# A change to a kernel

A Trainium2 kernel in raw Bass. Each change is traced through the code before it is run; then its result is given, and at the end why.

## The inputs

From the reference program:

~~~python
D_MODEL = 1024
BATCH = 1
SEQ = 1024
DEPTH = 1
CHUNK = 64
HEAD_DIM = 64
D_MIX = D_MODEL
DA = 3 * D_MIX // 8
DC = D_MIX // 4
DB = D_MIX - DA - DC
HA = DA // HEAD_DIM
HB = DB // HEAD_DIM
CONV_K = 4
LORA_W = 64
LORA_A = 64
LORA_G = 128
LORA_V = 32
RWKV_SIZES = (DB, DB, DB, LORA_W, LORA_A, LORA_G)
RWKV_COLS = sum(RWKV_SIZES)
S5_GC = 16
S5_G = DC // S5_GC
S5_P = 64
IN_SIZES = (DA, DA, DA, HA, HA, RWKV_COLS, DC)
IN_COLS = sum(IN_SIZES)
N_GROUPS = 4
EXPERTS_PER_GROUP = 8
N_EXPERTS = N_GROUPS * EXPERTS_PER_GROUP
TOP_K = 2
D_EXPERT = D_MODEL // 2
ROW_BLOCK = 128
NORM_EPS = 1e-6
HEAD_NORM_EPS = 1e-5
RWKV_GN_EPS = 64e-5
L2_EPS = 1e-12
IN_SPLITS = [int(s) for s in np.cumsum(IN_SIZES)[:-1]]
RWKV_SPLITS = [int(s) for s in np.cumsum(RWKV_SIZES)[:-1]]
kernel_name = 'hybrid_mlstm_rwkv7_s5_hmoe_adaln'
~~~

The reference program's inputs, by name, type and shape:

~~~text
x: float32 [1, 1024, 1024]
c: float32 [1, 1024]
ada_w: float32 [1, 1024, 6144]
ada_b: float32 [1, 6144]
norm_mix: float32 [1, 1024]
norm_ffn: float32 [1, 1024]
norm_final: float32 [1024]
w_in: float32 [1, 1024, 2828]
w_out: float32 [1, 1024, 1024]
mlstm_conv_w: float32 [1, 4, 384]
mlstm_conv_b: float32 [1, 384]
mlstm_w_q: float32 [1, 6, 64, 64]
mlstm_w_k: float32 [1, 6, 64, 64]
mlstm_b_i: float32 [1, 6]
mlstm_b_f: float32 [1, 6]
mlstm_norm_w: float32 [1, 384]
rwkv_mu: float32 [1, 1408]
rwkv_w0: float32 [1, 384]
rwkv_w_up: float32 [1, 64, 384]
rwkv_a0: float32 [1, 384]
rwkv_a_up: float32 [1, 64, 384]
rwkv_g_up: float32 [1, 128, 384]
rwkv_k_k: float32 [1, 384]
rwkv_k_a: float32 [1, 384]
rwkv_r_k: float32 [1, 6, 64]
rwkv_ln_w: float32 [1, 384]
rwkv_ln_b: float32 [1, 384]
rwkv_v0: float32 [0, 384]
rwkv_v_dn: float32 [0, 384, 32]
rwkv_v_up: float32 [0, 32, 384]
s5_a_re: float32 [1, 16, 64]
s5_a_im: float32 [1, 16, 64]
s5_log_dt: float32 [1, 16]
s5_b_re: float32 [1, 16, 64, 16]
s5_b_im: float32 [1, 16, 64, 16]
s5_c_re: float32 [1, 16, 16, 64]
s5_c_im: float32 [1, 16, 16, 64]
s5_d: float32 [1, 256]
s5_glu_w: float32 [1, 256, 256]
s5_glu_b: float32 [1, 256]
moe_w_rg: float32 [1, 1024, 4]
moe_b_rg: float32 [1, 4]
moe_w_re: float32 [1, 1024, 32]
moe_b_re: float32 [1, 32]
moe_w1: float32 [1, 32, 1024, 512]
moe_w3: float32 [1, 32, 1024, 512]
moe_w2: float32 [1, 32, 512, 1024]
~~~

## The kernel

This version passes the check below. Parts that the changes do not touch are left out, as marked.

~~~python
from contextlib import ExitStack, contextmanager
import numpy as np
import concourse.bass as bass
from concourse import mybir
F32 = mybir.dt.float32
I32 = mybir.dt.int32
ALU = mybir.AluOpType
ACT = mybir.ActivationFunctionType
AX = mybir.AxisListType
P = 128
D = 1024
S = 1024
KT = D // P
NT = S // P
# ... lines 15 to 25 left out
NG, EPG, NE = 4, 8, 32
DE = 512
UT = 32
UPB = (3, 2)
UPR = sum(UPB)
ROWS = UT * UPR
HALF_E = (NE - 2) // 2
MAX_EXTRA = 23
NV = 2 + HALF_E + MAX_EXTRA
NBLK = 2 * (HALF_E + MAX_EXTRA)
ROUTE_COLS = 2 * P + NG + NE + ROWS + NV + 2 * NT + (NE - 2) + NBLK + 1
# ... lines 37 to 42 stand in the diff
PB_AT = W13_STEP - 3 * (1 + S)
BIG = 1.0e30
NORM_EPS, HEAD_EPS, GN_EPS = 1e-6, 1e-5, 64e-5
RWKV_DECAY = -0.5 * float(np.exp(-0.5))
COLS = {}
# ... lines 48 to 55 left out
class Chain:
    def __init__(self, eng, sem):
        self.eng, self.sem, self.n = eng, sem, 0
    def add(self, ins):
        ins.then_inc(self.sem, 1)
        self.n += 1
    def sync(self):
        if self.n:
            self.eng.wait_ge(self.sem, self.n)
    def link(self, ins):
        self.add(ins)
        self.sync()
@contextmanager
def phase_semaphores(nc):
    taken = []
    def sem(name):
        taken.append(nc.alloc_semaphore(name))
        return taken[-1]
    yield sem
    nc.clear_and_free_semaphores(taken)
    nc.all_engine_barrier()
# ... lines 77 to 87 left out
def phase_norm1(nc, t, io):
    ps, hT = t["ps"], t["hT"]
    with ExitStack() as ctx:
        sb = lambda n, s, d=F32: ctx.enter_context(nc.sbuf_tensor(n, s, d))
        sem = ctx.enter_context(phase_semaphores(nc))
# ... lines 93 to 97 left out
        ss = sb("n1_ss", [P, NT])
# ... lines 99 to 102 left out
        sums_ready, var_ready, root_ready = sem("n1_sums"), sem("n1_var"), sem("n1_root")
        h_ready, tr_done, tr_taken = sem("n1_h_ready"), sem("n1_tr_done"), sem("n1_tr_taken")
        row_done, row_taken = sem("n1_row_done"), sem("n1_row_taken")
        mod_done, mod_ready, dve_c = sem("n1_mod_done"), sem("n1_mod_ready"), sem("n1_dve")
# ... lines 107 to 110 left out
        with nc.Block() as block:
            @block.sync
            def _(sp):
                sp.dma_start(t["cols"][:, :], io["cols"]).then_inc(const_in, 16)
                sp.dma_start(t["ident"][:, :], io["ident"]).then_inc(const_in, 16)
                for n in range(4):
                    sp.dma_start(xs[:, 2 * n:2 * n + 2, :], x[:, 2 * n:2 * n + 2, :]).then_inc(x_in[n], 16)
                for n in BY_HALF:
                    sp.dma_start(w[:, n, :, :], ada[:, :, n * 512:(n + 1) * 512]).then_inc(w_in[n], 16)
                for b in range(2):
                    load_w_in(sp, io, t, b)
            @block.gpsimd
            def _(pool):
                nc.gpsimd.memset(t["cond"][:, :, :], 0.0).then_inc(padded, 1)
                nc.gpsimd.memset(t["ones"][:, :], 1.0).then_inc(padded, 1)
            @block.scalar
            def _(act):
# ... lines 128 to 131 left out
                def take(i):
                    for half in range(2):
                        g = 2 * i + half
                        act.wait_ge(tr_done, g + 1)
                        A(hT[:, 4 * half:4 * half + 4, i * P:(i + 1) * P],
                          ps[4 + g % 4][:, :].rearrange("p (k n) -> p k n", k=4), ACT.Copy).then_inc(tr_taken, 1)
                for n in range(4):
                    act.wait_ge(x_in[n], 16)
                    for i in (2 * n, 2 * n + 1):
                        if i:
                            act.wait_ge(sums_ready, i)
                        A(junk[:, :], xs[:, i, :], ACT.Square, accum_out=ss[:, i:i + 1]).then_inc(sums_ready, 1)
                    act.wait_ge(var_ready, n + 1)
                    A(rstd[:, 2 * n:2 * n + 2], ss[:, 2 * n:2 * n + 2], ACT.Sqrt).then_inc(root_ready, 1)
# ... lines 146 to 156 left out
            def _(dve):
# ... lines 158 to 162 left out
                for n in range(4):
                    pair = slice(2 * n, 2 * n + 2)
                    dve.wait_ge(sums_ready, 2 * n + 2)
                    V.tensor_scalar(ss[:, pair], ss[:, pair], 1.0 / D, NORM_EPS, ALU.mult, ALU.add).then_inc(var_ready, 1)
# ... lines 167 to 217 left out
def phase_a(nc, t, io):
    ps = t["ps"]
    with ExitStack() as ctx:
        sb = lambda n, s, d=F32: ctx.enter_context(nc.sbuf_tensor(n, s, d))
        sem = ctx.enter_context(phase_semaphores(nc))
        ring = t["ring"]
# ... lines 224 to 252 left out
        x_ready, y_done, y_taken = sem("pa_x_ready"), sem("pa_y_done"), sem("pa_y_taken")
        yt_done, yt_taken, dve_c = sem("pa_yt_done"), sem("pa_yt_taken"), sem("pa_dve")
# ... lines 255 to 259 left out
        with nc.Block() as block:
            @block.sync
            def _(sp):
                sp.dma_start(braw[:, :, :, :], io["s5_bc"]).then_inc(small_in, 16)
                sp.dma_start(gluw[:, :, :], io["glu_w"].rearrange("o (k p) n -> p (o k) n", p=P)).then_inc(small_in, 16)
                sp.wait_ge(u_done, J5)
                load_w_in(sp, io, t, 2)
                sp.wait_ge(proj_done, 2 * tiles_to(1))
                load_w_in(sp, io, t, 3)
                sp.wait_ge(k_ready, 1)
                sp.wait_ge(pads, 3)
                for j in range(J5):
                    sp.dma_start(tz[j * GC:(j + 1) * GC, :, j * GC:], kt[:, :, 0:P - j * GC]).then_inc(tz_in, 16)
                for b in (4, 5):
                    sp.wait_ge(proj_done, 2 * tiles_to(b - 2))
                    load_w_in(sp, io, t, b)
            @block.gpsimd
            def _(pool):
                nc.gpsimd.memset(t["pB"][:, :, 0:1], 0.0).then_inc(pads, 1)
                nc.gpsimd.memset(xb[:, :, :, 0:1], 0.0).then_inc(pads, 1)
                nc.gpsimd.memset(tz[:, :, :], 0.0).then_inc(pads, 1)
            @block.scalar
            def _(act):
# ... lines 283 to 289 left out
                for j in range(J5):
                    act.wait_ge(u_done, j + 1)
                    A(um[:, :, j, :], ps[j % 2][:, 0:DC].rearrange("p (g c) -> p g c", g=G5), ACT.Copy).then_inc(u_taken, 1)
                for b in range(4):
                    act.wait_ge(us_done, b + 1)
                    A(us[:, 4 * b:4 * b + 4, :].rearrange("p g m -> p (g m)"), ps[2 + b][:, :], ACT.Copy).then_inc(us_taken, 1)
                for mt in range(len(tiles)):
                    for half in range(2):
                        g = 2 * mt + half
                        act.wait_ge(proj_done, g + 1)
                        A(t["pB"][:, mt, 1 + half * 512:1 + (half + 1) * 512], ps[g % 2][:, :], ACT.Copy).then_inc(proj_taken, 1)
# ... lines 301 to 338 left out
            def _(dve):
# ... lines 340 to 441 left out
                diag = tmp[0:GC, 0, 0:G5 * GC].rearrange("p (g c) -> p g c", g=G5)
# ... lines 443 to 476 left out
            def _(pe):
                mm, tr, ident = nc.tensor.matmul, nc.tensor.transpose, t["ident"][:, :]
# ... lines 479 to 564 left out
def phase_b(nc, t, io):
    ps = t["ps"]
    pB, at, bt, bonus, ec = t["pB"], t["a_til"], t["b_hat"], t["bonus"], t["chunk_decay"]
    with ExitStack() as ctx:
        sb = lambda n, s, d=F32: ctx.enter_context(nc.sbuf_tensor(n, s, d, side="right"))
        sem = ctx.enter_context(phase_semaphores(nc))
        ring = t["ring"]
# ... lines 572 to 582 left out
        kk_ready, sq_ready, ss_done, ss_taken, root = (sem("pb_kk"), sem("pb_sq"), sem("pb_ss_done"),
                                                       sem("pb_ss_taken"), sem("pb_root"))
        rk_ready, bon_done, bon_taken, q_free = sem("pb_rk"), sem("pb_bon_done"), sem("pb_bon_taken"), sem("pb_q_free")
        dve_c = sem("pb_dve")
# ... lines 587 to 589 left out
        with nc.Block() as block:
            @block.sync
            def _(sp):
                load_w_in(sp, io, t, 6)
                sp.dma_start(lora[:, :], io["lora"]).then_inc(small_in, 16)
                sp.dma_start(cst[:, :], io["rwkv_cst"]).then_inc(small_in, 16)
                sp.wait_ge(proj_done, n_cm)
                load_w_in(sp, io, t, 7)
            @block.gpsimd
            def _(pool):
                nc.gpsimd.memset(blank[:, :], 0.0).then_inc(blank_ready, 1)
                nc.gpsimd.memset(t["qk"][:, :, 0:CONV_K - 1], 0.0)
                nc.gpsimd.memset(t["seg64"][:, :], 1.0).then_inc(seg_ready, 1)
                pool.wait_ge(seg_ready, 1)
                nc.gpsimd.memset(t["seg64"][:, 0::HD], 0.0).then_inc(seg_ready, 1)
# ... lines 605 to 708 left out
            def _(pe):
# ... lines 710 to 741 left out
                def ss(q):
# ... lines 743 to 764 left out
def phase_c(nc, t, io):
    ps = t["ps"]
    pB, at, bt = t["pB"], t["a_til"], t["b_hat"]
    with ExitStack() as ctx:
        sb = lambda n, s, d=F32: ctx.enter_context(nc.sbuf_tensor(n, s, d, side="right"))
        sem = ctx.enter_context(phase_semaphores(nc))
# ... lines 771 to 805 left out
        var_ready, root = sem("pc_var"), sem("pc_root")
        o_ready, ot_done, ot_taken = sem("pc_o_ready"), sem("pc_ot_done"), sem("pc_ot_taken")
        ada_in, ada_used, mod_taken = [sem("pc_ada_in0"), sem("pc_ada_in1")], sem("pc_ada_used"), sem("pc_mod_taken")
        row_ready, cols_done = sem("pc_ada_row_ready"), sem("pc_ada_cols")
        dve_c, pool_c = sem("pc_dve"), sem("pc_pool")
# ... lines 811 to 816 left out
        sum_bank = lambda h: ps[h]
# ... lines 818 to 826 left out
        with nc.Block() as block:
            @block.sync
            def _(sp):
                sp.dma_start(msk[:, :], io["rwkv_masks"]).then_inc(small_in, 16)
                sp.dma_start(rows[:, :, :], io["rows_rwkv"].rearrange("p (a n) -> p a n", a=2)).then_inc(small_in, 16)
                sp.dma_start(gup[:, :], io["g_up"]).then_inc(small_in, 16)
                weights = io["ada_w"].rearrange("o (k p) n -> p (o k) n", p=P)
                for b in range(NB):
                    if b >= 2:
                        sp.wait_ge(ada_used, b - 1)
                    c0 = 2 * D + b * 256
                    sp.dma_start(ada[:, b % 2, :, :], weights[:, :, c0:c0 + 256]).then_inc(ada_in[b % 2], 16)
                sp.dma_start(t["pd_cst"][:, :], io["mlstm_cst"]).then_inc(t["pd_small_in"], 16)
                sp.dma_start(t["pd_wqk"][:, :, :, :], io["wqk"]).then_inc(t["pd_small_in"], 16)
                sp.dma_start(t["pd_nw"][:, :], io["rows_mlstm"]).then_inc(t["pd_small_in"], 16)
            @block.gpsimd
            def _(pool):
                nc.gpsimd.memset(st[:, :, :], 0.0).then_inc(zeroed, 1)
                ch = Chain(pool, pool_c)
                G = nc.gpsimd
                qk = t["qk"]
                for q in range(QA):
                    for b in reversed(range(S // CB)):
                        x = lambda j: qk[:, q, b * CB + j:b * CB + j + CB]
                        cw = lambda j: col(t, "conv_w", q * CONV_K + j)
                        ch.link(G.tensor_scalar(cv[:, 0, :], x(0), cw(0), col(t, "conv_b", q), ALU.mult, ALU.add))
                        for j in range(1, CONV_K):
                            ch.link(G.tensor_scalar(cv[:, 1, :], x(j), cw(j), None, ALU.mult))
                            o_ = x(CONV_K - 1) if j == CONV_K - 1 else cv[:, 0, :]
                            ch.link(G.tensor_tensor(o_, cv[:, 0, :], cv[:, 1, :], ALU.add))
# ... lines 857 to 981 left out
                def add(i, s, h):
                    hs = slice(3 * h, 3 * h + 3)
                    if s == 1:
                        dve.wait_ge(x_init, i + 1)
                    else:
                        dve.wait_ge(added[h], NAD * i + AD[s])
                    dve.wait_ge(st_done[h], NST * i + s + 1)
                    V.tensor_tensor(X[:, i % 2, hs, :], X[:, i % 2, hs, :], heads3(sum_bank(h)), ALU.add
                                    ).then_inc(added[h], 1)
# ... lines 991 to 1023 left out
                    ch.add(V.tensor_copy(id2[chunk_rows[c], :], t["ident"][chunk_rows[c], chunk_rows[c]]))
# ... lines 1025 to 1073 left out
            def _(pe):
                mm, tr = nc.tensor.matmul, nc.tensor.transpose
# ... lines 1076 to 1270 left out
def phase_d(nc, t, io):
    ps = t["ps"]
# ... lines 1273 to 1278 left out
    with ExitStack() as ctx:
        sb = lambda n, s, d=F32: ctx.enter_context(nc.sbuf_tensor(n, s, d, side="right"))
        sem = ctx.enter_context(phase_semaphores(nc))
# ... lines 1282 to 1313 left out
        var_ready, root, y_late = sem("pd_var"), sem("pd_root"), sem("pd_y_late")
        o_ready, mean_ready, dev_ready, sq_ready, factor_ready = (sem("pd_o"), sem("pd_mean"), sem("pd_dev"), sem("pd_sq"),
                                                                  sem("pd_factor"))
        dve_c, pool_c = sem("pd_dve"), sem("pd_pool")
# ... lines 1318 to 1331 left out
        LAST_PARTS = range(LOOP_PARTS[-1][-1] + 1, 2 * NT)
# ... lines 1333 to 1340 left out
        with nc.Block() as block:
            @block.sync
            def _(sp):
                sp.dma_start(w_part, io["w_out"].rearrange("o (k p) n -> p (o k) n", p=P)[:, 6:KT, :]).then_inc(parts_at, 16)
                sp.wait_ge(mod_row, 1)
                sp.dma_start(io["mod_rows"], mrow[:, :]).then_inc(mod_out, 16)
                sp.wait_ge(mod_out, 16)
                row_of = lambda lo, hi: io["mod_rows"][lo:hi, :].rearrange("(o r) n -> o (r n)", o=1)
                for a in range(3):
                    sp.dma_start(t["mod2"][:, a, :], row_of(a * KT, a * KT + KT).broadcast_to([P, D])).then_inc(mod_in, 16)
                for g in range(4):
                    sp.dma_start(t["gate2"][UT * g:UT * g + UT, :],
                                 row_of(3 * KT + 2 * g, 3 * KT + 2 * g + 2).broadcast_to([UT, D // 4])).then_inc(mod_in, 16)
                sp.wait_ge(m_ready, 1)
                sp.dma_start(m_rows, M[:, :]).then_inc(m_out, 16)
                sp.wait_ge(m_out, 16)
                for i in range(NT):
                    src = m_rows[i * HA:(i + 1) * HA, :].rearrange("(o h) n -> o (h n)", o=1).broadcast_to([P, HA * P])
                    if i >= 4:
                        sp.wait_ge(e_ready, HA * (i - 3))
                    sp.dma_start(Mb[:, i % 4, :, :].rearrange("p h n -> p (h n)"), src).then_inc(mb_in[i], 16)
                sp.dma_start(t["wout_lo"][:, :, :], io["w_out"].rearrange("o (k p) n -> p (o k) n", p=P)[:, 0:3, :]
                             ).then_inc(t["wout_lo_in"], 16)
                sp.wait_ge(mod_in, 112)
# ... lines 1365 to 1405 left out
            def _(act):
# ... lines 1407 to 1468 left out
                late = list(LAST_PARTS)
# ... lines 1470 to 1474 left out
            def _(dve):
# ... lines 1476 to 1533 left out
                def variance(g):
                    m = mom[:, 2, tiles(g), :]
                    ch.sync()
                    V.tensor_scalar(m, m, 4.0 * HEAD_EPS, None, ALU.add).then_inc(var_ready, 1)
                def factor(g):
                    n = tiles(g)
                    dve.wait_ge(root, g + 1)
                    ch.link(V.reciprocal(mom[:, 3, n, :], mom[:, 2, n, :]))
                    V.tensor_tensor(mom[:, 3, n, :], mom[:, 3, n, :], mom[:, 0, n, :], ALU.mult).then_inc(factor_ready, 1)
                def output(i):
# ... lines 1544 to 1548 left out
                    dve.wait_ge(o_ready, 1)
# ... lines 1550 to 1592 left out
                V.scalar_tensor_tensor(ov, ov, 1.0, nw[:, :].unsqueeze(1).broadcast_to([P, NT, DA]), ALU.add, ALU.mult
                                       ).then_inc(o_ready, 1)
# ... lines 1595 to 1619 left out
            def _(pe):
                mm, tr = nc.tensor.matmul, nc.tensor.transpose
                ident = t["ident"]
# ... lines 1623 to 1695 left out
                tr(ps[7][0:4 * KT, 0:P], t["mod_cols"][:, :], ident[:, :]).then_inc(mod_turned, 1)
# ... lines 1697 to 1709 left out
                mm(ps[1][0:G, P:P + NT], pair_rows, mp[:, 0:NT], start=True, stop=True).then_inc(mp_done, 1)
# ... lines 1711 to 1739 left out
                late = list(LAST_PARTS)
# ... lines 1741 to 1763 left out
def load_w2(eng, io, t, u, expert):
    eng.dma_start(w2_slot(t, u), io["moe_w2"][bass.ds(expert, 1), :, :].rearrange("e p n -> (e p) n")).then_inc(t["w2_in"][u], 16)
def gather_rows(pool, io, t, u, lo, n, index, landed):
    pool.indirect_dma_start(out=t["xg"][lo:lo + n, u, :], out_offset=None, in_=io["h2"],
                            in_offset=bass.IndirectOffsetOnAxis(ap=index, axis=0), bounds_check=S - 1, oob_is_err=False
                            ).then_inc(landed, 16)
def phase_e(nc, t, io):
    ps = t["ps"]
    mod, x1 = t["mod2"], t["x1"]
    with ExitStack() as ctx:
        sb = lambda n, s, d=F32: ctx.enter_context(nc.sbuf_tensor(n, s, d, side="right"))
        sem = ctx.enter_context(phase_semaphores(nc))
        wr = sb("pe_wr", [P, KT, NG + NE])
        br = sb("pe_br", [P, NG + NE])
        diag = sb("pe_diag", [P, 2, 512])
# ... lines 1779 to 1784 left out
        ss = sb("pe_ss", [P, 3, NT])
        lg = sb("pe_lg", [P, NT, NG + NE])
        R = sb("pe_R", [P, 8, NT])
        g4 = sb("pe_g4", [P, 3, NT, NG])
        e32 = sb("pe_e32", [P, 6, NT, NE])
        place = sb("pe_place", [P, 3, 2 * NT])
        cum = sb("pe_cum", [P, NT + 1, NE])
        cb = sb("pe_cb", [P, 9, NE])
# ... lines 1793 to 1798 stand in the diff
        early_ready, early_done, early_tab = sem("pe_early_ready"), sem("pe_early_done"), sem("pe_early_tab")
        early = sb("pe_early", [P, 2, NT])
        held_ready, row_of_blocks = sem("pe_held_ready"), sem("pe_row_of_blocks")
        mix_done, x1_ready, mix_taken = sem("pe_mix_done"), sem("pe_x1_ready"), sem("pe_mix_taken")
        sq, var_ready, root, h2_ready = sem("pe_sq"), sem("pe_var"), sem("pe_root"), sem("pe_h2_ready")
# ... lines 1804 to 1806 left out
        cum_ready, rank_done, dve_c = sem("pe_cum"), sem("pe_rank"), sem("pe_dve")
# ... lines 1808 to 1820 left out
        with nc.Block() as block:
# ... lines 1822 to 1846 left out
            def _(pool):
                ch = Chain(pool, pool_c)
                nc.gpsimd.memset(t["xg"][:, :, :], 0.0).then_inc(rows_blank, 1)
                for i in range(NT):
                    ch.link(nc.gpsimd.tensor_tensor(x1[:, i, :], x1[:, i, :], mod[:, 0, :], ALU.mult))
                    pool.wait_ge(x_in[i], 16)
                    nc.gpsimd.tensor_tensor(x1[:, i, :], x1[:, i, :], xr[:, i % 3, :], ALU.add).then_inc(u_ready, 1)
                pool.wait_ge(early_tab, 1)
                pool.wait_ge(rows_blank, 1)
                for u in range(2):
                    pool.wait_ge(h2_out[u], 16 * (NT // 2))
                for u in range(2):
                    gather_rows(nc.gpsimd, io, t, u, 0, UT * UPB[0], t["tab"][0:UT * UPB[0], 0, u:u + 1], t["x_in"][u])
            @block.scalar
            def _(act):
                A = nc.scalar.activation
                for i in range(NT + 2):
                    if 1 <= i <= NT:
                        act.wait_ge(var_ready, i)
                        A(ss[:, 1, i - 1:i], ss[:, 1, i - 1:i], ACT.Sqrt).then_inc(root, 1)
                    if i < NT:
                        act.wait_ge(x1_ready, i + 1)
                        if i:
                            act.wait_ge(sq, i)
                        A(tmp[:, 1, :], x1[:, i, :], ACT.Square, accum_out=ss[:, 0, i:i + 1]).then_inc(sq, 1)
                    if i >= 2:
                        for g in range(2):
                            act.wait_ge(t_done, 2 * (i - 2) + g + 1)
                            if i >= 4:
                                act.wait_ge(lg_done, i - 3)
                            A(hT[:, (i - 2) % 2, 4 * g:4 * g + 4, :], ps[4 + g][:, :].rearrange("p (k n) -> p k n", k=4),
                              ACT.Copy).then_inc(t_taken, 1)
                act.wait_ge(x_ready, 1)
                A(g4[:, 1, :, :], g4[:, 1, :, :], ACT.Exp).then_inc(x_done, 1)
                A(R[:, 5, :], R[:, 5, :], ACT.Exp).then_inc(x_done, 1)
            @block.vector
            def _(dve):
# ... lines 1884 to 1931 left out
                def variance(i):
                    dve.wait_ge(sq, i + 1)
                    V.tensor_scalar(ss[:, 1, i:i + 1], ss[:, 0, i:i + 1], 1.0 / D, NORM_EPS, ALU.mult, ALU.add
                                    ).then_inc(var_ready, 1)
                def normed(i):
                    dve.wait_ge(root, i + 1)
# ... lines 1938 to 1950 left out
                for i in range(NT):
# ... lines 1952 to 1956 left out
                    dve.sem_inc(x1_ready, 1)
# ... lines 1958 to 1970 left out
                dve.sem_inc(cum_ready, 1)
                dve.sem_inc(x_ready, 1)
                dve.wait_ge(rank_done, 1)
                cnt = ps[1][:, 0:NE]
                many, rank, room, start, more, extra, extra_end, shift, turn_ = (cb[:, k, :] for k in range(9))
# ... lines 1976 to 1992 left out
                V.tensor_scalar(t["tab"][:, 0, 0:2], ps[4][0:UT * UPB[0], 0:2], float(S), None, ALU.add).then_inc(early_tab, 1)
# ... lines 1994 to 2017 left out
                pos, round_, slot = (place[:, k, :] for k in range(3))
# ... lines 2019 to 2025 left out
                for k in range(2):
                    V.tensor_tensor(hot_slot[k], slot_no.unsqueeze(1).broadcast_to([P, NT, ROWS]),
                                    slot[:, k * NT:k * NT + NT].unsqueeze(2).broadcast_to([P, NT, ROWS]), ALU.is_equal
                                    ).then_inc(hot_ready, 1)
# ... lines 2030 to 2033 left out
                                               ALU.add, ALU.mult))
                ch.add(V.tensor_reduce(held_by[ranked, :], match[ranked, rest], AX.X, ALU.add))
# ... lines 2036 to 2046 stand in the diff
                                           ALU.add))
                V.tensor_scalar(t["tab"][0:UT, 2, :], ps[7][0:UT, 0:NV], float(S), None, ALU.add).then_inc(tab_ready, 1)
# ... lines 2049 to 2052 left out
                ch.link(V.reciprocal(R[:, 1, :], R[:, 1, :]))
# ... lines 2054 to 2058 left out
            def _(pe):
# ... lines 2060 to 2096 left out
                        nc.tensor.matmul(ps[3][:, :], t["ident"][:, :], cst[:, 0:512], start=True, stop=True)
# ... lines 2098 to 2130 left out
                for a in range(2 * NT):
                    k, i = divmod(a, NT)
                    if i == 0:
                        pe.wait_ge(hot_ready, k + 1)
                    for bank, n in ((2, slice(UT, ROWS)), (7, slice(0, UT))):
                        last = nc.tensor.matmul(ps[bank][0:n.stop - n.start, 0:NV], hot_slot[k][:, i, n], hot_round[:, a, :],
# ... lines 2137 to 2139 left out
                nc.tensor.matmul(ps[3][0:1, 0:NBLK], held_by[:, :], to_blocks, start=True, stop=True).then_inc(row_of_blocks, 1)
def phase_moe(nc, t, io):
    ps = t["ps"]
# ... lines 2143 to 2148 stand in the diff
        t["third"] = sb("mo_third", [P, W13 + KF * D])
        token_id = sb("mo_token", [UT * UPB[1], 3], I32)
        xT = sb("mo_xT", [P, 2, KT, UT * UPB[0]])
        th = sb("mo_th", [P, UPB[0], P])
        hh = sb("mo_hh", [P, UPB[0], P])
        hhT = sb("mo_hhT", [P, UPB[0], KF, UT])
        yb = sb("mo_y", [UT * UPB[0], 2, D])
# ... lines 2156 to 2162 stand in the diff
        s_done, y_taken, dve_c = sem("mo_s_done"), sem("mo_y_taken"), sem("mo_dve")
        ident, blk, xg = t["ident"], t["blk"], t["xg"]
# ... lines 2165 to 2175 stand in the diff
                self.w, self.w_loads, self.low, self.x_at = w, w_loads, low, x_at
            def h(self, i):
                return ps[h_banks[self.u][i]][:, 0:2 * P].rearrange("p (c n) -> p c n", c=2)
        def first_blocks():
            return [Block(u, u, UPB[0], UPB[0] * u, UPB[0] * u, UPR * u, 1, u, 1, 0, 0) for u in range(2)]
        def round_blocks(r):
            third = isinstance(r, int) and r == 0
            return [Block(2 * r + 2 + u, u, UPB[u], FIRST + UPR * r + UPB[0] * u, UPB[0] * u,
# ... lines 2184 to 2187 left out
        with nc.Block() as block:
            @block.sync
            def _(sp):
                def expert(r, u):
                    return sp.value_load(blk[0:1, bass.ds(2 * r + u, 1)], min_val=0, max_val=NE - 1)
                def first_weights(r, u, freed_by, through):
# ... lines 2194 to 2197 left out
                    sp.wait_ge(f_done, through)
# ... lines 2199 to 2209 left out
                first_weights(1, 0, 1, FIRST)
                second_weights(0, 1, UPB[0])
                second_weights(1, 0, FIRST)
                first_weights(1, 1, 3, FIRST + UPR)
                with sp.Fori(0, n - 1) as r0:
                    r = r0 + 1
                    first_weights(r + 1, 0, 2 * r + 2, FIRST + UPR * r + UPB[0])
                    second_weights(r, 1, FIRST + UPR * r)
# ... lines 2218 to 2230 stand in the diff
                    rows = UT * UPB[1]
                    pool.wait_ge(t_done, 2 * (2 * r + u) + 2)
                    if u == 0:
                        nc.gpsimd.tensor_copy(token_id[0:UT, 2:3], t["tab"][0:UT, 2, bass.ds(r + 2, 1)]).then_inc(token_ready, 1)
                    nc.gpsimd.tensor_copy(token_id[0:rows, u:u + 1], t["tab"][0:rows, u, bass.ds(r + 2, 1)]).then_inc(token_ready, 1)
                    pool.wait_ge(token_ready, 3 * r + u + 2)
                    pool.sem_inc(held, 1)
# ... lines 2238 to 2240 left out
                def store(x):
                    for i in range(x.units):
                        pool.wait_ge(y_taken, x.n + i + 1)
                        pool.sem_inc(held, 1)
# ... lines 2245 to 2262 left out
                with pool.Fori(0, n) as r:
                    round_(r + 1, round_blocks(r))
                round_(n + 1, round_blocks(n), more=1)
# ... lines 2266 to 2278 stand in the diff
                    act.wait_ge(t_done, 2 * x.b + g + 1)
                    A(xT[:, x.u, 4 * g:4 * g + 4, 0:n], x_bank[:, 0:4 * n].rearrange("p (k n) -> p k n", k=4),
                      ACT.Copy).then_inc(t_taken, 1)
                def step(x, p=None, nxt=None):
# ... lines 2283 to 2287 left out
                    for i in range(x.units):
                        act.wait_ge(f_done, x.n + i + 1)
# ... lines 2290 to 2299 left out
                step(x[1], x[0], nxt=round_blocks(0)[0])
                round_(0, x)
                with act.Fori(0, n - 1) as r:
# ... lines 2303 to 2308 stand in the diff
                def swiglu(x, i):
                    dst, h = hh[:, i, :], x.h(i)
                    dve.wait_ge(tanh_done, x.n + i + 1)
                    V.scalar_tensor_tensor(dst, th[:, i, :], 1.0, h[:, 0, :], ALU.add, ALU.mult).then_inc(dve_c, 1)
                    dve.wait_ge(dve_c, x.n + i + 1)
                    V.tensor_tensor(dst, dst, h[:, 1, :], ALU.mult).then_inc(hh_ready, 1)
                def result(x, i, first=False, last=None):
# ... lines 2316 to 2318 left out
                    bank = y_bank if last is None else end_banks[last % 2]
# ... lines 2320 to 2323 left out
                    last_op.then_inc(y_taken, 1)
# ... lines 2325 to 2340 left out
                step(x[1], x[0], first=True)
                round_(0, x, first=True)
# ... lines 2343 to 2351 stand in the diff
                def tokens(x, g):
                    if g == 0:
# ... lines 2354 to 2358 left out
                    pe.sem_inc(x_held, 1)
                    rows = UT * UPB[0]
                    for k in range(4):
                        last = tr(x_bank[:, k * rows:(k + 1) * rows], xg[0:rows, x.u, 4 * g + k::KT], ident[0:rows, 0:rows])
                    last.then_inc(t_done, 1)
                def products(x, i, c):
                    for k in range(KPC * c, KPC * c + KPC):
                        for j in range(KF):
                            last = mm(x.h(i)[32 * j:32 * j + 32, :, :], xT[:, x.u, k, x.x_at + UT * i:x.x_at + UT * i + UT],
                                      w13[x.w][:, k, :, j * P:(j + 1) * P], start=(k == 0), stop=(k == KT - 1))
                    return last
# ... lines 2370 to 2376 stand in the diff
                    if last:
                        pe.wait_ge(y_taken, x.n + i - 1)
                    elif i or not isinstance(x.n, int) or x.n:
                        pe.wait_ge(y_taken, x.n + i)
# ... lines 2381 to 2388 left out
                def step(x, p=None, nxt=None, free=None, end=False):
                    pe.wait_ge(t_taken, 2 * x.b + 2)
                    for c in range(CHUNKS):
                        pe.wait_ge(w13_in[x.w][c], 16 * x.w_loads)
                        for i in range(x.units):
# ... lines 2394 to 2396 left out
                            if c == CHUNKS - 1:
                                last.then_inc(f_done, 1)
# ... lines 2399 to 2421 left out
                step(x[1], x[0], round_blocks(0)[0], free=UPB[0])
                round_(0, x, free=FIRST)
                with pe.Fori(0, n - 1) as r:
                    round_(r + 1, round_blocks(r))
                round_(n, round_blocks(n - 1), more=False)
                b = round_blocks(n)[1]
# ... lines 2428 to 2500 stand in the diff
    io["h2"] = nc.dram_tensor("h2_rows", (S, D), F32, kind="Internal").ap()
    io["y_rows"] = nc.dram_tensor("y_rows", (NV * ROWS, D), F32, kind="Internal").ap()
    with ExitStack() as ctx:
        def put(stack, name, shape, dtype=F32, side="left"):
            t[name] = stack.enter_context(nc.sbuf_tensor(name, shape, dtype, side=side))
        t = {"psum": ctx.enter_context(nc.psum_tensor("bank", [P, 8, 512], F32))}
        t["ps"] = [t["psum"][:, i, :] for i in range(8)]
        put(ctx, "ident", [P, P])
        with ExitStack() as late, ExitStack() as mix:
# ... lines 2510 to 2515 left out
            sem = shared.enter_context(phase_semaphores(nc))
# ... lines 2517 to 2520 left out
            with ExitStack() as heads:
                with ExitStack() as norm, phase_semaphores(nc) as sem:
# ... lines 2523 to 2541 left out
                with phase_semaphores(nc) as sem:
                    t["pd_small_in"] = sem("pd_small_in")
                    phase_c(nc, t, io)
                    put(late, "x1", [P, NT, D], side="right")
                    put(late, "gate2", [P, D // 4], side="right")
# ... lines 2547 to 2553 stand in the diff
            put(late, "wout", [P, KT, D], side="right")
            phase_e(nc, t, io)
# ... lines 2556 to 2562 stand in the diff
    tile_cols = lambda v: v.reshape(-1, P).T
    cols = np.zeros((P, NCOLS), f)
    def put(name, v):
        lo, hi = COLS[name]
        cols[:v.shape[0], lo:hi] = v
# ... lines 2568 to 2633 left out
    for lo, hi, v in zip(ends[:-1], ends[1:], (np.arange(ROWS), np.arange(NV), np.concatenate([token, token], axis=1),
                                               np.arange(NE - 2), to_blocks, place_no)):
# ... lines 2636 to 2657 left out
    arrays, io = {}, {}
# ... lines 2659 to 2661 left out
        io[name] = nc.dram_tensor(f"in_{name}", a.shape, mybir.dt.from_np(a.dtype), kind="ExternalInput").ap()
# ... lines 2663 to 2666 left out
~~~

## The check

Each version is built for the chip and then run in the instruction-level simulator with its race detector on. The run must end, and the outputs must be finite and agree with the reference within bounds. A version can fail by a data race, a semaphore race, a deadlock, NaN or inf, wrong values, a read of memory that it has not written, or a refusal by the build. The simulator fills memory that was never written with NaN and refuses most reads of bytes that still belong to an earlier tile. The race detector takes semaphore waits and drains, with what follows from them, as order. Queue order serves between TensorE's matmuls and transposes, except in the row-tile case below; on another engine it does not order a compute instruction's write after an earlier compute instruction's read, whatever the distance. It also counts as data races, when nothing orders them, two engines on one PSUM bank and 32-partition quadrant, reads included; two matmuls from different row tiles of one tiling mode into one bank and quadrant; and two Pool instructions in which different Q7 cores both read or both write the same 16 partitions, the cores being counted from each operand's start partition. A wait on an engine's compute instruction covers its earlier compute instructions. Most reads of SBUF or PSUM bytes last written under another tensor's name are refused, padding included.

## Change 1, to the kernel above

~~~diff
--- before.py
+++ after.py
@@ -37,6 +37,7 @@
 MLSTM_COLS = HA + NT * HA + NT + 2 + (QA + 1) * P
 CHUNKS, KPC = 4, KT // 4
 ROUND = 1.5 * 2 ** 23
+FAR = 2 ** 20
 W13 = 2 * KT * DE
 W13_STEP = W13 + 16
 QK_AT = 2 * S
@@ -1793,6 +1794,7 @@
         match = sb("pe_match", [P, NE])
         held_by = sb("pe_held_by", [P // 2, 1])
         bf = sb("pe_bf", [1, 4])
+        late_from = sb("pe_late_from", [P, 1])
         wout_in, x_in = [sem(f"pe_wout{k}") for k in range(6)], [sem(f"pe_x_in{i}") for i in range(NT)]
         small_in, cst_in = sem("pe_small_in"), sem("pe_cst_in")
         hot_ready, tab_done, tab_ready = sem("pe_hot_ready"), sem("pe_tab_done"), sem("pe_tab_ready")
@@ -2036,11 +2038,17 @@
                 ch.link(V.tensor_scalar(match[late_, :], extra_end[late_, :], place_no[late_, :], None, ALU.is_le))
                 ch.link(V.tensor_reduce(held_by[late_, :], match[late_, :], AX.X, ALU.add))
                 V.tensor_scalar(held_by[late_, :], held_by[late_, :], float(NE - 1), None, ALU.min).then_inc(held_ready, 1)
+                dve.wait_ge(hot_ready, 2)
                 for k in range(4):
                     ch.add(V.tensor_scalar(bf[:, k:k + 1], extra_end[0:1, NE - 1:NE], float(HALF_E - k), None, ALU.add))
                 ch.sync()
                 ch.add(V.tensor_copy(t["blk"][:, NBLK:NBLK + 4], bf[:, :]))
-                ch.add(V.tensor_copy(t["pos"][:, :], pos))
+                ch.link(V.tensor_scalar(late_from[:, :], extra_end[:, NE - 1:NE], float(ROWS), float((HALF_E + 1) * ROWS),
+                                        ALU.mult, ALU.add))
+                ch.link(V.tensor_scalar(slot, pos, late_from[:, :], float(FAR), ALU.is_ge, ALU.mult))
+                ch.add(V.tensor_tensor(t["pos"][:, 0, :], pos, slot, ALU.add))
+                ch.link(V.tensor_scalar(slot, slot, -1.0, float(FAR), ALU.mult, ALU.add))
+                ch.add(V.tensor_tensor(t["pos"][:, 1, :], pos, slot, ALU.add))
                 dve.wait_ge(tab_done, 1)
                 for u in range(2):
                     ch.add(V.tensor_scalar(t["tab"][0:2 * UT, u, 2:], ps[2][2 * UT * u:2 * UT * u + 2 * UT, 2:NV], float(S), None,
@@ -2143,6 +2151,7 @@
     KF = DE // P
     DQ = D // 4
     FIRST = 2 * UPB[0]
+    W2_FREE = (W13 + KF * D) // D
     with ExitStack() as ctx:
         sb = lambda n, s, d=F32: ctx.enter_context(nc.sbuf_tensor(n, s, d))
         sem = ctx.enter_context(phase_semaphores(nc))
@@ -2156,7 +2165,6 @@
         y_out = [sem(f"mo_y_out{i}") for i in range(FIRST)]
         end_out = sem("mo_end_out")
         token_ready, held, x_held = sem("mo_token"), sem("mo_held"), sem("mo_x_held")
-        all_written = sem("mo_all_written")
         t_done, t_taken = sem("mo_t_done"), sem("mo_t_taken")
         c_done, f_done, tanh_done, hh_ready = sem("mo_c_done"), sem("mo_f_done"), sem("mo_tanh"), sem("mo_hh")
         hT_done, hT_taken = sem("mo_hT_done"), sem("mo_hT_taken")
@@ -2165,11 +2173,25 @@
         w13_in, w2_in, x_in, x_low = t["w13_in"], t["w2_in"], t["x_in"], t["x_low"]
         w13 = [w13_slot(t, u).rearrange("p (k c n) -> p k c n", k=KT, c=2) for u in range(3)]
         w2 = [w2_slot(t, u).rearrange("p (k n) -> p k n", k=KF) for u in range(3)]
-        x_bank = ps[0]
+        x_bank, t_bank = ps[6], ps[0]
         h_banks = ((1, 2, 3), (4, 5, 3))
         y_bank = ps[7][:, 0:DQ]
         end_banks = (y_bank, x_bank[:, 0:DQ])
         y_rows = io["y_rows"].rearrange("(w s) n -> w s n", s=UT)
+        x1, wts, pos = t["x1"], t["wts"], t["pos"]
+        freed = lambda lo, n: t["big"][:, lo:lo + n]
+        nf, sq_out = freed(4 * D, D), freed(5 * D, D)
+        diag = freed(6 * D, 8 * P).rearrange("p (i k n) -> p i k n", i=NT // 2, k=2)
+        y_of = lambda a: t["third"][:, a * D:(a + 1) * D] if a < W2_FREE else freed((a - W2_FREE) * D, D)
+        ss = sb("mo_ss", [P, 3, NT])
+        sum_banks = (2, 4, 0, 6)
+        sum_bank = lambda i: t["psum"][:, sum_banks[i // 2]:sum_banks[i // 2] + 2, :].rearrange("p b n -> p (b n)")
+        nf_in, y_in = sem("mo_nf_in"), [sem(f"mo_y_in{i}") for i in range(NT)]
+        diag_ready, summed = sem("mo_diag"), sem("mo_summed")
+        x2_ready, sq, var_ready, root, o_ready, out_done = (sem("mo_x2"), sem("mo_sqs"), sem("mo_var"), sem("mo_root"),
+                                                            sem("mo_o"), sem("mo_out"))
+        out_c = sem("mo_out_dve")
+        out = io["out"].rearrange("b (i p) d -> p (b i) d", p=P)
         class Block:
             def __init__(self, b, u, units, n, y, row, loads, w, w_loads, low, x_at):
                 self.b, self.u, self.units, self.n, self.y, self.row, self.loads = b, u, units, n, y, row, loads
@@ -2218,13 +2240,18 @@
                     first_weights(r + 1, 1, 2 * r + 3, FIRST + UPR * r + UPR)
                     second_weights(r + 1, 0, FIRST + UPR * r + UPB[0])
                 second_weights(n, 1, FIRST + UPR * n)
+                sp.wait_ge(f_done, FIRST + UPR * n + UPB[0])
+                sp.dma_start(nf, io["rows_norm"]).then_inc(nf_in, 16)
                 for x in round_blocks(n):
                     for i in range(x.units):
                         sp.wait_ge(y_taken, x.n + i + 1)
                         sp.sem_inc(held, 1)
                         sp.dma_start(y_rows[bass.ds(x.row + i, 1), :, :].rearrange("w s n -> (w s) n"), yb[UT * i:UT * i + UT, x.u, :]
                                      ).then_inc(end_out, 16)
-                sp.wait_ge(end_out, 16 * UPR)
+                for i in range(NT):
+                    sp.wait_ge(o_ready, i + 1)
+                    sp.dma_start(out[:, i, :], x1[:, i, :]).then_inc(out_done, 16)
+                sp.wait_ge(out_done, 16 * NT)
             @block.gpsimd
             def _(pool):
                 def gather(r, u):
@@ -2266,13 +2293,30 @@
                 round_(n + 2, round_blocks(n + 1), more=0)
                 for i in range(FIRST):
                     pool.wait_ge(y_out[i], 16 * n + 48 if i < UPR else 16)
-                pool.sem_inc(all_written, 1)
+                    pool.sem_inc(held, 1)
+                def rows_of(i, k, late):
+                    a = k * NT + i
+                    nc.gpsimd.indirect_dma_start(
+                        out=y_of(2 * i + k), out_offset=None, in_=io["y_rows"],
+                        in_offset=bass.IndirectOffsetOnAxis(ap=pos[:, late, a:a + 1], axis=0),
+                        bounds_check=NV * ROWS - 1, oob_is_err=False).then_inc(y_in[i], 16)
+                for i in range(NT):
+                    if 2 * i == W2_FREE:
+                        pool.wait_ge(f_done, FIRST + UPR * (n + 2) + UPB[0])
+                        pool.sem_inc(held, 1)
+                    for k in range(2):
+                        rows_of(i, k, 0)
+                pool.wait_ge(end_out, 16 * UPR)
+                for i in range(NT):
+                    pool.wait_ge(y_in[i], 32)
+                    for k in range(2):
+                        rows_of(i, k, 1)
             @block.scalar
             def _(act):
                 A = nc.scalar.activation
                 def turned(x):
                     act.wait_ge(hT_done, x.b + 1)
-                    A(hhT[:, 0:x.units, :, :].rearrange("p i j s -> p (i j s)"), ps[6][:, 0:x.units * P], ACT.Copy
+                    A(hhT[:, 0:x.units, :, :].rearrange("p i j s -> p (i j s)"), t_bank[:, 0:x.units * P], ACT.Copy
                       ).then_inc(hT_taken, 1)
                 def tokens(x, g):
                     n = UT * UPB[0]
@@ -2303,6 +2347,16 @@
                     round_(r + 1, round_blocks(r))
                 round_(n, round_blocks(n - 1), more=False)
                 turned(round_blocks(n)[1])
+                for i in range(NT):
+                    if i % 2:
+                        act.wait_ge(summed, i // 2 + 1)
+                    else:
+                        act.wait_ge(x2_ready, i // 2 + 1)
+                    if i:
+                        act.wait_ge(sq, i)
+                    A(sq_out, sum_bank(i) if i % 2 else x1[:, i, :], ACT.Square, accum_out=ss[:, 0, i:i + 1]).then_inc(sq, 1)
+                    act.wait_ge(var_ready, i + 1)
+                    A(ss[:, 1, i:i + 1], ss[:, 1, i:i + 1], ACT.Sqrt).then_inc(root, 1)
             @block.vector
             def _(dve):
                 V = nc.vector
@@ -2343,9 +2397,41 @@
                 with dve.Fori(0, n - 1) as r:
                     round_(r + 1, round_blocks(r))
                 round_(n, round_blocks(n - 1), end=True)
+                dve.wait_ge(f_done, FIRST + UPR * n + UPB[0])
+                for i in range(NT // 2):
+                    for k in range(2):
+                        V.tensor_scalar(diag[:, i, k, :], ident[:, :], wts[:, k, 2 * i + 1:2 * i + 2], None, ALU.mult
+                                        ).then_inc(diag_ready, 1)
                 b = round_blocks(n)[1]
                 for i in range(b.units):
                     result(b, i, last=UPB[0] + i)
+                ch = Chain(dve, out_c)
+                def gathered(i):
+                    dve.wait_ge(y_in[i], 64)
+                    ch.link(V.scalar_tensor_tensor(x1[:, i, :], y_of(2 * i), wts[:, 0, i:i + 1], x1[:, i, :], ALU.mult, ALU.add))
+                    V.scalar_tensor_tensor(x1[:, i, :], y_of(2 * i + 1), wts[:, 1, i:i + 1], x1[:, i, :], ALU.mult, ALU.add
+                                           ).then_inc(x2_ready, 1)
+                def variance(i):
+                    dve.wait_ge(sq, i + 1)
+                    V.tensor_scalar(ss[:, 1, i:i + 1], ss[:, 0, i:i + 1], 1.0 / D, NORM_EPS, ALU.mult, ALU.add
+                                    ).then_inc(var_ready, 1)
+                def finish(i):
+                    dve.wait_ge(root, i + 1)
+                    ch.link(V.reciprocal(ss[:, 2, i:i + 1], ss[:, 1, i:i + 1]))
+                    V.scalar_tensor_tensor(x1[:, i, :], sum_bank(i) if i % 2 else x1[:, i, :], ss[:, 2, i:i + 1], nf,
+                                           ALU.mult, ALU.mult).then_inc(o_ready, 1)
+                gathered(0)
+                dve.wait_ge(nf_in, 16)
+                for i in range(2, NT, 2):
+                    variance(i - 2)
+                    gathered(i)
+                    finish(i - 2)
+                    variance(i - 1)
+                    finish(i - 1)
+                variance(NT - 2)
+                finish(NT - 2)
+                variance(NT - 1)
+                finish(NT - 1)
             @block.tensor
             def _(pe):
                 mm, tr = nc.tensor.matmul, nc.tensor.transpose
@@ -2370,7 +2456,7 @@
                 def turn(x):
                     for i in range(x.units):
                         pe.wait_ge(hh_ready, x.n + i + 1)
-                        last = tr(ps[6][:, i * P:(i + 1) * P], hh[:, i, :], ident[:, :])
+                        last = tr(t_bank[:, i * P:(i + 1) * P], hh[:, i, :], ident[:, :])
                     last.then_inc(hT_done, 1)
                 def second(x, i, last=None):
                     bank = y_bank if last is None else end_banks[last % 2]
@@ -2428,73 +2514,20 @@
                 turn(b)
                 for i in range(b.units):
                     second(b, i, UPB[0] + i)
-def phase_out(nc, t, io):
-    x1 = t["x1"]
-    with ExitStack() as ctx:
-        sb = lambda n, s, d=F32: ctx.enter_context(nc.sbuf_tensor(n, s, d))
-        sem = ctx.enter_context(phase_semaphores(nc))
-        nf = sb("po_nf", [P, D])
-        yg = sb("po_y", [P, NT, 2, D])
-        sq_out = sb("po_sq", [P, D])
-        ss = sb("po_ss", [P, 3, NT])
-        nf_in, y_in = sem("po_nf_in"), [sem(f"po_y_in{i}") for i in range(NT)]
-        x2_ready, sq, var_ready, root, o_ready, out_done = (sem("po_x2"), sem("po_sqs"), sem("po_var"), sem("po_root"),
-                                                            sem("po_o"), sem("po_out"))
-        dve_c = sem("po_dve")
-        out = io["out"].rearrange("b (i p) d -> p (b i) d", p=P)
-        with nc.Block() as block:
-            @block.sync
-            def _(sp):
-                sp.dma_start(nf[:, :], io["rows_norm"]).then_inc(nf_in, 16)
-                for i in range(NT):
-                    sp.wait_ge(o_ready, i + 1)
-                    sp.dma_start(out[:, i, :], x1[:, i, :]).then_inc(out_done, 16)
-                sp.wait_ge(out_done, 16 * NT)
-            @block.gpsimd
-            def _(pool):
-                for i in range(NT):
-                    for k in range(2):
-                        a = k * NT + i
-                        nc.gpsimd.indirect_dma_start(
-                            out=yg[:, i, k, :], out_offset=None, in_=io["y_rows"],
-                            in_offset=bass.IndirectOffsetOnAxis(ap=t["pos"][:, a:a + 1], axis=0)).then_inc(y_in[i], 16)
-            @block.scalar
-            def _(act):
-                for i in range(NT):
-                    act.wait_ge(x2_ready, i + 1)
-                    if i:
-                        act.wait_ge(sq, i)
-                    nc.scalar.activation(sq_out[:, :], x1[:, i, :], ACT.Square, accum_out=ss[:, 0, i:i + 1]).then_inc(sq, 1)
-                    act.wait_ge(var_ready, i + 1)
-                    nc.scalar.activation(ss[:, 1, i:i + 1], ss[:, 1, i:i + 1], ACT.Sqrt).then_inc(root, 1)
-            @block.vector
-            def _(dve):
-                ch = Chain(dve, dve_c)
-                V = nc.vector
-                def variance(i):
-                    dve.wait_ge(sq, i + 1)
-                    V.tensor_scalar(ss[:, 1, i:i + 1], ss[:, 0, i:i + 1], 1.0 / D, NORM_EPS, ALU.mult, ALU.add
-                                    ).then_inc(var_ready, 1)
-                def finish(i):
-                    dve.wait_ge(root, i + 1)
-                    ch.link(V.reciprocal(ss[:, 2, i:i + 1], ss[:, 1, i:i + 1]))
-                    V.scalar_tensor_tensor(x1[:, i, :], x1[:, i, :], ss[:, 2, i:i + 1], nf[:, :], ALU.mult, ALU.mult
-                                           ).then_inc(o_ready, 1)
-                for i in range(NT):
-                    dve.wait_ge(y_in[i], 32)
-                    if i == 0:
-                        dve.wait_ge(nf_in, 16)
-                    a, b = yg[:, i, 0, :], yg[:, i, 1, :]
-                    ch.link(V.scalar_tensor_tensor(x1[:, i, :], a, t["wts"][:, 0, i:i + 1], x1[:, i, :], ALU.mult, ALU.add))
-                    V.scalar_tensor_tensor(x1[:, i, :], b, t["wts"][:, 1, i:i + 1], x1[:, i, :], ALU.mult, ALU.add
-                                           ).then_inc(x2_ready, 1)
-                    if i:
-                        variance(i - 1)
-                    if i >= 2:
-                        finish(i - 2)
-                finish(NT - 2)
-                variance(NT - 1)
-                finish(NT - 1)
+                def add(i, lhs, rhs, start=False, stop=False):
+                    bank = sum_banks[i // 2]
+                    for hf in range(2):
+                        last = mm(ps[bank + hf], lhs, rhs[:, hf * 512:hf * 512 + 512], start=start, stop=stop)
+                    return last
+                for i in range(1, NT, 2):
+                    if i == NT - 1:
+                        pe.wait_ge(y_taken, FIRST + UPR * (n + 1))
+                    add(i, ident[:, :], x1[:, i, :], start=True)
+                pe.wait_ge(diag_ready, NT)
+                for i in range(1, NT, 2):
+                    pe.wait_ge(y_in[i], 64)
+                    add(i, diag[:, i // 2, 0, :], y_of(2 * i))
+                    add(i, diag[:, i // 2, 1, :], y_of(2 * i + 1), stop=True).then_inc(summed, 1)
 def build_program(nc, io):
     io["mod_rows"] = nc.dram_tensor("mod_rows", (4 * KT, P), F32, kind="Internal").ap()
     io["m_rows"] = nc.dram_tensor("m_rows", (NT * HA, P), F32, kind="Internal").ap()
@@ -2547,7 +2580,7 @@
                     t["mod2"] = t["pB"][:, 8:11, 0:D]
                     phase_d(nc, t, io)
             put(late, "wts", [P, 2, NT], side="right")
-            put(late, "pos", [P, 2 * NT], I32, side="right")
+            put(late, "pos", [P, 2, 2 * NT], I32, side="right")
             put(late, "blk", [1, NBLK + 4], I32, side="right")
             put(late, "tab", [UT * UPB[0], 3, NV], I32, side="right")
             put(late, "xg", [UT * UPB[0], 2, D], side="right")
@@ -2556,7 +2589,6 @@
             phase_moe(nc, t, io)
             shared.close()
             mix.close()
-            phase_out(nc, t, io)
 def host_layout(inp):
     f = np.float32
     a = {k: np.asarray(v) for k, v in inp.items()}
~~~

### Trace

**Step 1. Hunks, in order.**
- `FAR = 2 ** 20` is a constant.
- phase_e gets `late_from` [P,1], 4 bytes per partition.
- phase_e Vector tail: waits `hot_ready` at 2, forms `late_from`, reuses `slot` as a mask, and writes `t["pos"]` in two planes.
- phase_moe: `W2_FREE`; `all_written` goes; `x_bank` moves to ps[6] and `t_bank` is ps[0].
- New views on `big`/`third`, sum banks (2,3),(4,5),(0,1),(6,7), `mo_ss`, and new semaphores.
- SP: `nf` load, last stores, output stores instead of a wait on `end_out`.
- Pool: two gather passes per tile, `late` 0 and 1.
- ACT: Square/Sqrt tail. DVE: `diag`, `gathered`, `variance`, `finish`. PE: `t_bank`, `add` sums.
- phase_out goes; `pos` becomes [P,2,16].

**Step 2. `hot_ready` wait and the first rewrite of `slot`.** `slot` is `place[:, 2, :]`. Its readers in view are the two `hot_slot` instructions, each `.then_inc(hot_ready, 1)`. `dve.wait_ge(hot_ready, 2)` makes both complete before `ch.link(V.tensor_scalar(slot, pos, late_from...))`. That first overwrite is ordered. `late_from` is linked before its use as a pointer scalar, so that read is ordered as well.

**Step 3. The remaining lines on `slot`.** In order:
- `ch.link(V.tensor_scalar(slot, pos, late_from[:, :], float(FAR), ALU.is_ge, ALU.mult))`
- `ch.add(V.tensor_tensor(t["pos"][:, 0, :], pos, slot, ALU.add))`
- `ch.link(V.tensor_scalar(slot, slot, -1.0, float(FAR), ALU.mult, ALU.add))`
- `ch.add(V.tensor_tensor(t["pos"][:, 1, :], pos, slot, ALU.add))`

`Chain.add` only does `ins.then_inc(self.sem, 1)` and `self.n += 1`. `link` does `add` and then `sync`, so its wait comes after its own instruction. Let the count be m after the first line, with a wait for m. The second line issues and will raise the count to m+1, with no wait. The third issues at once; its wait for m+2 stands behind it.

Question: does anything order the second line's read of `slot` before the third line's write to all of `slot`? No wait or drain stands between. The check states that queue order on an engine other than TensorE does not order a write after an earlier read. Both instructions cover the same [P,16] floats. This is an unordered read and write of the same SBUF bytes, present in every run because no loop or branch guards it. The fourth line does follow the wait for m+2, so only the pair two–three is open.

**Step 4. Values of the two planes.** `late_from` = (extra + 16)·160, with ROWS = 160. The SP's last round N comes from the `bf` constants; windows 0 and 1 belong to the first blocks, and round r would be window r+2. Blocks stored last lie in window N+2, which equals extra+16 when N = extra+14, as `HALF_E - 1` gives. Early rows get mask 0 in plane 0 and FAR in plane 1; late rows the reverse. FAR plus pos is below 2^24 and above `NV * ROWS - 1` = 6399, so skipped rows are out of bounds with `oob_is_err=False`. Every row is fetched exactly once. The line that assigns each engine its n is left out.

**Step 5. Views and sizes.** W13 = 8192 and KF·D = 4096, so W2_FREE = 12 and `third` has exactly 12 rows of D. `y_of(12..15)` lies in `big` 0..4096; `nf` in 4096..5120, `sq_out` to 6144, `diag` to 7168, under 8192. No overlap arises. The layout of `w13_slot` is left out.

**Step 6. Release of `big`.** SP and DVE wait `f_done` at 6+5n+3, which is through block u=0 of the last round. Pool waits 6+5(n+2)+3; its last store is `round_blocks(n + 1)` while SP stores `round_blocks(n)`, so Pool's n is two less and the numbers agree. Its `y_out` count 16n+48 = 16(n+3) matches first blocks plus rounds 0..N-1. ACT's `sq_out` write follows `x2_ready`, raised by DVE behind its own `f_done` wait.

**Step 7. Gather counts.** `y_in[i]` gets 32 from pass 0, Pool waits 32, then pass 1 brings 64. Consumers wait for 64. The Trainium skill's DMA page says only the full count proves landing; both waits are full counts. Pass 1 follows `pool.wait_ge(end_out, 16 * UPR)`, so the late rows are in DRAM. Pass 0 may run beside the end stores, but its in-range indices name other rows.

**Step 8. PSUM banks.** The final block b has u=1 and two units: h in banks 4 and 5, turned in bank 0, results alternating between 7 and 6. PE add i=1 uses 2,3; i=3 uses 4,5, after `turn(b)` waited `hh_ready`, which follows DVE's and ACT's reads of h. For i=5, banks 0,1: bank 0 is read by ACT's `turned`, and the wait inside `second` is left out. For i=7, banks 6,7: `pe.wait_ge(y_taken, FIRST + UPR * (n + 1))` is the total, 6+5(n+1), so all results are taken. ACT reads `sum_bank(i)` after `summed`; DVE's `finish` reads it after `root`, hence after ACT's Square. These close on their waits.

**Step 9. Operand rules and end.** `finish` for odd i has one PSUM tensor input, an SBUF scalar and SBUF `nf`, which the skill's one-PSUM-input rule for VectorE allows. Each matmul writes 512 fp32, one bank. `x1` odd tiles are rewritten only after `root`, past the PE sums. Even tiles: `gathered` links its first instruction before the second; ACT's read precedes `finish` through `sq` and `variance`. DVE sequence for i=2: variance(0), gathered(2), finish(0), variance(1), finish(1); ACT tile 1 needs `summed` 1, and tile 2 needs `x2_ready` 2, already issued. No cycle shows. `all_written` had no printed waiter, and the diff removes none.

**Step 10. Weighing.** Every other access examined has a printed wait, save for lines left out. The read of `slot` into `t["pos"][:, 0, :]` followed by the unwaited overwrite of `slot` is open on every schedule, in phase_e, before any phase_moe access runs. Even if the silicon gave right values, the detector would be expected to report it. The forecast is a data race at that pair.

Verdict before the run: it fails with a data race (chance of passing: 6 in 100).

### Result

The version passed the check. It also gave the right result on a Trainium2 chip.

## Why change 1 passed

A near version failed with a data race:

~~~text
RaceCondition: Single-core race (core 0)
WRITE(mo_third) without proper synchronization with prior op WRITE(mo_third) that updates mo_y_in0 to 16, but this WRITE only waited on mo_y_in0 >= 0 since its last clear or decrement (167 increments before that are not counted). Both are SDMA packets (numbered per (queue, engine) ring, over the whole run, in the order their producers registered them): prior is packets on SWDGE queue 0 (qPoolDynamic) engines 0,1,2,3,4,5,6,7,8,9,10,11,12,13,14,15 (#123 on engine 0); current is packets on SWDGE queue 0 (qPoolDynamic) engines 0,1,2,3,4,5,6,7,8,9,10,11,12,13,14,15 (#139 on engine 0): same ring (en [cut]
[cut]
~~~

From that version to this one:

~~~diff
--- before.py
+++ after.py
@@ -2309,4 +2309,5 @@
                 pool.wait_ge(end_out, 16 * UPR)
                 for i in range(NT):
+                    pool.wait_ge(y_in[i], 32)
                     for k in range(2):
                         rows_of(i, k, 1)
~~~

The easiest place to break is the pair of gather passes. `rows_of(i, k, 0)` and `rows_of(i, k, 1)` name the same destination `y_of(2 * i + k)` and both raise `y_in[i]`. `pool.wait_ge(y_in[i], 32)` makes both pass 0 gathers of tile i land before pass 1 writes there, and consumers wait for 64.

The near version differs only by lacking that line. Its message names two writes of `mo_third`: the prior raised `mo_y_in0` to 16, the current waited only for `>= 0`. #123 to #139 is 16 packets on one engine, the number of gathers in pass 0, so the pair is likely `rows_of(0, 0, 0)` and `rows_of(0, 0, 1)`.

The rule is in the DMA page: one queue does not order a DMA's write after an earlier DMA's write, the full completion count does. Which rows are written depends on `bounds_check` skipping; each row is in range in only one pass, so corruption on a chip without the wait is not run and unclear.

The pair the trace blamed, a read of `slot` then its overwrite, was not reported, and the chip run was right. No line printed orders it; why the detector accepts it is not shown.

The trace in hindsight. Step 3 went wrong, and step 10 rested the verdict on it: "an unordered read and write of the same SBUF bytes, present in every run". The absence of a wait was read correctly, but a report on every schedule was taken as all but certain from the worded check alone. The run contradicts that.

For the chip, the trace did not ask whether the overwrite could overtake the read. The Trainium skill calls VectorE strict FIFO, but it also says that a next op that is not held starts before the pipe empties; the stale cases it measured are reads after writes. In FIFO order the overwrite is taken up after the read, which makes overtaking implausible. That argument does not explain the detector.

Step 7 reached the line that mattered, `pool.wait_ge(y_in[i], 32)`, with correct counts, but treated it as a landing count and did not state that it orders two writes to one destination. The recounted numbers of steps 4, 5, 6 and 8 hold.

To carry over. When a gather is split into two passes into one destination, look for a wait on the first pass's full completion count before the second is issued, even on one queue.
